# Probability-times-value accumulation of the grouped-query heads: pass structure, PE column tiles and the pacing budget

A Trainium2 kernel in Tile, reviewed for correctness before it was run.

## The reference

~~~python
import math
import jax
import jax.numpy as jnp
from jax import lax
import numpy as np
D_MODEL = 1024
BATCH = 1
SEQ = 2048
DEPTH = 1
GRID_W = 64
CTX_LEN = 256
POOL_GROUPS = 4
POOL_GROUP_DIM = 128
POOL_WIDTH = POOL_GROUPS * POOL_GROUP_DIM
POOL_WINDOWS = (2, 4, 8, 16)
DIFF_HEADS = 4
DIFF_HEAD_DIM = 64
DIFF_WIDTH = DIFF_HEADS * 2 * DIFF_HEAD_DIM
GQA_HEADS = 8
GQA_KV_HEADS = 2
GQA_HEAD_DIM = 64
GQA_GROUP = GQA_HEADS // GQA_KV_HEADS
GQA_WIDTH = GQA_HEADS * GQA_HEAD_DIM
GQA_KV_WIDTH = GQA_KV_HEADS * GQA_HEAD_DIM
N_BRANCHES = 3
BRANCH_WIDTH = 512
IN_SPLITS = (POOL_WIDTH, POOL_WIDTH, DIFF_WIDTH, DIFF_WIDTH, DIFF_WIDTH, DIFF_WIDTH,
             GQA_WIDTH, GQA_KV_WIDTH, GQA_KV_WIDTH, GQA_WIDTH, N_BRANCHES * D_MODEL)
IN_WIDTH = 2 * POOL_WIDTH + 4 * DIFF_WIDTH + 2 * GQA_WIDTH + 2 * GQA_KV_WIDTH + N_BRANCHES * D_MODEL
ROPE_AXIS_DIM = 32
ROPE_BASE = 10000.0
Q_BLOCK = 128
NORM_EPS = 1e-6
kernel_name = "hybrid_pool_diffattn_gqa_diffusion_block"
def _rmsnorm(x, g):
    x32 = x.astype(jnp.float32)
    y = x32 * lax.rsqrt(jnp.mean(x32 * x32, axis=-1, keepdims=True) + NORM_EPS)
    return (y * g.astype(jnp.float32)).astype(x.dtype)
def _rope_tables(n):
    rows = n // GRID_W
    row = jnp.repeat(jnp.arange(rows, dtype=jnp.float32), GRID_W)
    col = jnp.tile(jnp.arange(GRID_W, dtype=jnp.float32), rows)
    inv = jnp.power(ROPE_BASE, -jnp.arange(0, ROPE_AXIS_DIM, 2, dtype=jnp.float32) / ROPE_AXIS_DIM)
    ang_r = row[:, None] * inv[None, :]
    ang_c = col[:, None] * inv[None, :]
    return (jnp.cos(ang_r), jnp.sin(ang_r), jnp.cos(ang_c), jnp.sin(ang_c))
def _rotate(x, cos, sin):
    m = x.shape[-1] // 2
    x1 = x[..., :m].astype(jnp.float32)
    x2 = x[..., m:].astype(jnp.float32)
    cos = cos[:, None, :]
    sin = sin[:, None, :]
    return jnp.concatenate([x1 * cos - x2 * sin, x1 * sin + x2 * cos], axis=-1).astype(x.dtype)
def _rope_2d(x, tables):
    cr, sr, cc, sc = tables
    return jnp.concatenate([_rotate(x[..., :ROPE_AXIS_DIM], cr, sr),
                            _rotate(x[..., ROPE_AXIS_DIM:], cc, sc)], axis=-1)
def _split_proj(p):
    out = []
    o = 0
    for w in IN_SPLITS:
        out.append(p[..., o:o + w])
        o += w
    return out
def _centred_mean_minus_self(u, window):
    n = u.shape[1]
    left = window // 2
    right = window - 1 - left
    u32 = u.astype(jnp.float32)
    cs = jnp.pad(jnp.cumsum(u32, axis=1), ((0, 0), (1, 0), (0, 0)))
    t = jnp.arange(n)
    hi = jnp.minimum(t + right + 1, n)
    lo = jnp.maximum(t - left, 0)
    s = jnp.take(cs, hi, axis=1) - jnp.take(cs, lo, axis=1)
    cnt = (hi - lo).astype(jnp.float32)[None, :, None]
    return (s / cnt - u32).astype(u.dtype)
def _pool_mixer(u, pool_w, pool_scale):
    b, n, _ = u.shape
    ug = u.reshape(b, n, POOL_GROUPS, POOL_GROUP_DIM)
    pooled = jnp.stack([_centred_mean_minus_self(ug[:, :, g], w) for g, w in enumerate(POOL_WINDOWS)], axis=2)
    mixed = jnp.einsum('bngc,gcd->bngd', pooled, pool_w).reshape(b, n, POOL_WIDTH)
    return mixed * pool_scale
def _heads(pieces, diff_q_norm, diff_k_norm, gqa_q_norm, gqa_k_norm, tables):
    b, n, _ = pieces[0].shape
    def prep(t, nh, g):
        t = _rmsnorm(t.reshape(b, n, nh, -1), g)
        return t if tables is None else _rope_2d(t, tables)
    dq = prep(pieces[2], 2 * DIFF_HEADS, diff_q_norm).reshape(b, n, DIFF_HEADS, 2, DIFF_HEAD_DIM)
    dk = prep(pieces[3], 2 * DIFF_HEADS, diff_k_norm).reshape(b, n, DIFF_HEADS, 2, DIFF_HEAD_DIM)
    dv = pieces[4].reshape(b, n, DIFF_HEADS, 2 * DIFF_HEAD_DIM)
    gq = prep(pieces[6], GQA_HEADS, gqa_q_norm).reshape(b, n, GQA_KV_HEADS, GQA_GROUP, GQA_HEAD_DIM)
    gk = prep(pieces[7], GQA_KV_HEADS, gqa_k_norm)
    gv = pieces[8].reshape(b, n, GQA_KV_HEADS, GQA_HEAD_DIM)
    return dq, dk, dv, gq, gk, gv
def _diff_core(q, k, v, lam):
    s = jnp.einsum('bqhcd,bkhcd->bhcqk', q, k).astype(jnp.float32) * (DIFF_HEAD_DIM ** -0.5)
    p = jax.nn.softmax(s, axis=-1)
    a = (p[:, :, 0] - lam * p[:, :, 1]).astype(v.dtype)
    return jnp.einsum('bhqk,bkhe->bqhe', a, v)
def _diff_post(o, diff_subln, lam_init):
    o = _rmsnorm(o, diff_subln) * (1.0 - lam_init)
    return o.reshape(o.shape[:2] + (DIFF_WIDTH,))
def _gqa_core(q, k, v):
    s = jnp.einsum('bqgrd,bkgd->bgrqk', q, k).astype(jnp.float32) * (GQA_HEAD_DIM ** -0.5)
    p = jax.nn.softmax(s, axis=-1).astype(v.dtype)
    return jnp.einsum('bgrqk,bkgd->bqgrd', p, v)
def _query_blocks(q):
    b, n = q.shape[:2]
    q = q.reshape((b, n // Q_BLOCK, Q_BLOCK) + q.shape[2:])
    return jnp.moveaxis(q, 1, 0)
def _merge_blocks(o):
    o = jnp.moveaxis(o, 0, 1)
    return o.reshape((o.shape[0], o.shape[1] * o.shape[2]) + o.shape[3:])
def _merge(pieces, pool_o, diff_o, gqa_o, w_branch, w_out):
    gqa_o = gqa_o.reshape(gqa_o.shape[:2] + (GQA_WIDTH,))
    b0 = pool_o * jax.nn.silu(pieces[1])
    b1 = diff_o * jax.nn.silu(pieces[5])
    b2 = gqa_o * jax.nn.silu(pieces[9])
    g0, g1, g2 = jnp.split(jax.nn.sigmoid(pieces[10]), N_BRANCHES, axis=-1)
    y = g0 * (b0 @ w_branch[0]) + g1 * (b1 @ w_branch[1]) + g2 * (b2 @ w_branch[2])
    return y @ w_out
def _layer(x, xc, c_act, cc_act, rope, lam_init, ctx_out,
           ada_w, ada_b, norm_g, w_in, pool_w, pool_scale,
           diff_q_norm, diff_k_norm, diff_lambda, diff_subln,
           gqa_q_norm, gqa_k_norm, w_branch, w_out):
    shift, scale, gate = jnp.split(c_act @ ada_w + ada_b, 3, axis=-1)
    shift_c, scale_c, gate_c = jnp.split(cc_act @ ada_w + ada_b, 3, axis=-1)
    h = _rmsnorm(x, norm_g) * (1.0 + scale[:, None, :]) + shift[:, None, :]
    hc = _rmsnorm(xc, norm_g) * (1.0 + scale_c) + shift_c
    p = _split_proj(h @ w_in)
    pc = _split_proj(hc @ w_in)
    dq, dk, dv, gq, gk, gv = _heads(p, diff_q_norm, diff_k_norm, gqa_q_norm, gqa_k_norm, rope)
    dqc, dkc, dvc, gqc, gkc, gvc = _heads(pc, diff_q_norm, diff_k_norm, gqa_q_norm, gqa_k_norm, None)
    lam_p = diff_lambda.astype(jnp.float32)
    lam = jnp.exp(jnp.sum(lam_p[0] * lam_p[1])) - jnp.exp(jnp.sum(lam_p[2] * lam_p[3])) + lam_init
    dk_all = jnp.concatenate([dkc, dk], axis=1)
    dv_all = jnp.concatenate([dvc, dv], axis=1)
    gk_all = jnp.concatenate([gkc, gk], axis=1)
    gv_all = jnp.concatenate([gvc, gv], axis=1)
    diff_o = _merge_blocks(lax.map(lambda qb: _diff_core(qb, dk_all, dv_all, lam), _query_blocks(dq)))
    gqa_o = _merge_blocks(lax.map(lambda qb: _gqa_core(qb, gk_all, gv_all), _query_blocks(gq)))
    pool_o = _pool_mixer(p[0], pool_w, pool_scale)
    out = _merge(p, pool_o, _diff_post(diff_o, diff_subln, lam_init), gqa_o, w_branch, w_out)
    x_new = x + gate[:, None, :] * out
    if ctx_out:
        diff_oc = _diff_core(dqc, dkc, dvc, lam)
        gqa_oc = _gqa_core(gqc, gkc, gvc)
        pool_oc = _pool_mixer(pc[0], pool_w, pool_scale)
        out_c = _merge(pc, pool_oc, _diff_post(diff_oc, diff_subln, lam_init), gqa_oc, w_branch, w_out)
        xc = xc + gate_c * out_c
    return x_new, xc
def setup_inputs(seed: int = 0) -> dict:
    key = jax.random.key(seed)
    ks = jax.random.split(key, 18)
    f32 = jnp.float32
    def nrm(k, shape, s):
        return jax.random.normal(k, shape, f32) * s
    def gain(k, shape):
        return 1.0 + 0.02 * jax.random.normal(k, shape, f32)
    return {
        "x": nrm(ks[0], (BATCH, SEQ, D_MODEL), 1.0),
        "c": nrm(ks[1], (BATCH, D_MODEL), 1.0),
        "ctx": nrm(ks[2], (BATCH, CTX_LEN, D_MODEL), 1.0),
        "c_ctx": nrm(ks[3], (D_MODEL,), 1.0),
        "ada_w": nrm(ks[4], (DEPTH, D_MODEL, 3 * D_MODEL), D_MODEL ** -0.5),
        "ada_b": nrm(ks[5], (DEPTH, 3 * D_MODEL), 0.01),
        "norm_g": gain(ks[6], (DEPTH, D_MODEL)),
        "w_in": nrm(ks[7], (DEPTH, D_MODEL, IN_WIDTH), D_MODEL ** -0.5),
        "pool_w": nrm(ks[8], (DEPTH, POOL_GROUPS, POOL_GROUP_DIM, POOL_GROUP_DIM), POOL_GROUP_DIM ** -0.5),
        "pool_scale": gain(ks[9], (DEPTH, POOL_WIDTH)),
        "diff_q_norm": gain(ks[10], (DEPTH, DIFF_HEAD_DIM)),
        "diff_k_norm": gain(ks[11], (DEPTH, DIFF_HEAD_DIM)),
        "diff_lambda": nrm(ks[12], (DEPTH, 4, DIFF_HEAD_DIM), 0.1),
        "diff_subln": gain(ks[13], (DEPTH, 2 * DIFF_HEAD_DIM)),
        "gqa_q_norm": gain(ks[14], (DEPTH, GQA_HEAD_DIM)),
        "gqa_k_norm": gain(ks[15], (DEPTH, GQA_HEAD_DIM)),
        "w_branch": nrm(ks[16], (DEPTH, N_BRANCHES, BRANCH_WIDTH, D_MODEL), BRANCH_WIDTH ** -0.5),
        "w_out": nrm(ks[17], (DEPTH, D_MODEL, D_MODEL), D_MODEL ** -0.5),
    }
def reference(x, c, ctx, c_ctx, ada_w, ada_b, norm_g, w_in, pool_w, pool_scale,
              diff_q_norm, diff_k_norm, diff_lambda, diff_subln, gqa_q_norm, gqa_k_norm,
              w_branch, w_out):
    rope = _rope_tables(x.shape[1])
    c_act = jax.nn.silu(c)
    cc_act = jax.nn.silu(c_ctx)
    xc = ctx
    for l in range(DEPTH):
        lam_init = 0.8 - 0.6 * math.exp(-0.3 * l)
        x, xc = _layer(x, xc, c_act, cc_act, rope, lam_init, l < DEPTH - 1,
                       ada_w[l], ada_b[l], norm_g[l], w_in[l], pool_w[l], pool_scale[l],
                       diff_q_norm[l], diff_k_norm[l], diff_lambda[l], diff_subln[l],
                       gqa_q_norm[l], gqa_k_norm[l], w_branch[l], w_out[l])
    return x
_first_inputs = setup_inputs
def setup_inputs(seed=0):
    import zlib
    import numpy as np
    out = dict(_first_inputs(seed))
    spreads = {}
    factors = {'ctx': 7.485,
     'ada_b': 6.172,
     'norm_g': 6.059,
     'pool_scale': 23.676,
     'diff_q_norm': 8.0,
     'diff_k_norm': 21.736,
     'diff_lambda': 8.0,
     'diff_subln': 64.0,
     'gqa_q_norm': 23.081,
     'gqa_k_norm': 22.488}
    for name, (base, spread) in spreads.items():
        noise = np.random.default_rng([zlib.crc32(name.encode()), seed]).standard_normal(out[name].shape)
        drawn = base * np.exp(spread * noise) if base else spread * noise
        out[name] = jnp.asarray(drawn.astype(out[name].dtype))
    for name, factor in factors.items():
        out[name] = (out[name] * factor).astype(out[name].dtype)
    return out
_narrow_inputs = setup_inputs
def setup_inputs(seed=0):
    out = dict(_narrow_inputs(seed))
    wider = {'pool_scale': 3.46, 'diff_subln': 9.52, 'gqa_q_norm': 6.58, 'gqa_k_norm': 6.45}
    for name, times in wider.items():
        mean = out[name].mean()
        out[name] = (mean + times * (out[name] - mean)).astype(out[name].dtype)
    return out
_drawn_inputs = setup_inputs
def setup_inputs(seed=0):
    import zlib
    import numpy as np
    out = dict(_drawn_inputs(seed))
    spreads = {}
    factors = {}
    for name, (base, spread) in spreads.items():
        noise = np.random.default_rng([zlib.crc32(name.encode()), seed]).standard_normal(out[name].shape)
        drawn = base * np.exp(spread * noise) if base else spread * noise
        out[name] = jnp.asarray(drawn.astype(out[name].dtype))
    for name, factor in factors.items():
        out[name] = (out[name] * factor).astype(out[name].dtype)
    return out
~~~

## The kernel before

This version passed the check below.

Parts that the change does not touch are left out, as marked.

~~~python
import math
from contextlib import ExitStack
import numpy as np
import concourse.bass as bass
import concourse.tile as tile
from concourse import mybir
from concourse.masks import make_identity
from concourse._compat import with_exitstack
F16 = mybir.dt.float16
F32 = mybir.dt.float32
F32R = mybir.dt.float32r
I32 = mybir.dt.int32
AF = mybir.ActivationFunctionType
ALU = mybir.AluOpType
AX = mybir.AxisListType
PSUM = bass.MemoryType.PSUM
DRAM = bass.MemoryType.DRAM
P = 128
D = 1024
KT = D // P
SEQ = 2048
CTX = 256
NTOK = SEQ + CTX
NT = NTOK // P
NCT = CTX // P
GRID_W = 64
EPS = 1e-6
LAM_INIT = 0.8 - 0.6 * math.exp(0.0)
PSC = 4096.0
VTOP = 512.0
HTOP = 8192.0
WTOP = 16384.0
TINY = 2.0 ** -30
CH = 512
NCH = SEQ // CH
HALO = 8
NKT = NTOK // P
SA = 1024
SB = NTOK - SA
ENG = mybir.EngineType
ORDER = {ENG.PE, ENG.DVE, ENG.Activation, ENG.Pool, ENG.SP}
TAIL_UNITS = 12
HEAD_UNITS = 4
QKV_CHUNKS = {"dk": (0, 512), "dv": (512, 512), "gkv": (1024, 256), "dq": (1280, 512), "gq": (1792, 512)}
QKV_ORDER = ('dv', 'dk', 'dq', 'gq', 'gkv')
GAIN = {"dq": 0, "dk": 1, "gq": 2, "gk": 3}
@with_exitstack
def block_kernel(ctx: ExitStack, tc, x, xT, ctxt, cc, ada_w, ada_bT, norm_gT, w_qkv, w_gate, gains,
# ... lines 49 to 52 left out
    cst = ctx.enter_context(tc.tile_pool(name="cst", bufs=1))
    drm = ctx.enter_context(tc.tile_pool(name="drm", bufs=1, space=DRAM))
    def dram(name, shape, dt=F32):
        return drm.tile(list(shape), dt, name=name, tag=name)
# ... lines 57 to 66 left out
    ident = cst.tile([P, P], F32, name="ident")
    make_identity(nc, ident)
    ones = cst.tile([P, 1], F32, name="ones")
    nc.vector.memset(ones, 1.0)
    mhalf = cst.tile([P, 64], F32, name="mhalf")
    nc.vector.memset(mhalf, -0.5)
    shiftT = cst.tile([P, KT, 2], F32, name="shiftT")
    gainT = cst.tile([P, KT, 2], F32, name="gainT")
    gateT = cst.tile([P, KT], F32, name="gateT")
    vscale = cst.tile([P, 2], F32, name="vscale")
    oscale = cst.tile([P, 2], F32, name="oscale")
    neglam = cst.tile([P, 1], F32, name="neglam")
    lscale = cst.tile([P, 1], F32, name="lscale")
    escale = cst.tile([P, 2], F32, name="escale")
    gws = cst.tile([P, 1], F32, name="gws")
    ginv = cst.tile([P, 2], F32, name="ginv")
# ... lines 83 to 93 left out
    shp = ctx.enter_context(tc.tile_pool(name="shp", bufs=1))
    shs = ctx.enter_context(tc.tile_pool(name="shs", bufs=1, space=PSUM))
    ctx.enter_context(tc.manual_schedule(engines=ORDER))
    def s8(name, shape, dt):
        return shp.tile(shape, dt, name=name, tag="s8", bufs=8)
    def raw(name):
        return shp.tile([P, 512], F32, name=name, tag="raw", bufs=4)
    def acc(name):
        return shs.tile([P, 512], F32, name=name, tag="acc", bufs=3)
    def scale_of(pool, top, mx, name):
        n = mx.shape[-1]
        undo = pool.tile([P, n], F32, name=name + "u", tag=name + "u", bufs=2)
        do = pool.tile([P, n], F32, name=name + "d", tag=name + "d", bufs=2)
# ... lines 107 to 111 left out
    LAST = [16 + 8 * br + KT - 1 for br in range(3)]
    cols = [i for i in range(40) if i not in LAST] + LAST
    units = [(c, i) for i in cols for c in range(NCH)]
    gate_raws, gate_split, gate_now = [], [], [None]
    on_act = [True]
    def col_load(n):
        if n < len(cols):
# ... lines 119 to 122 left out
    def col_split(n):
        if n < len(cols):
            w = shp.tile([P, 2, KT, P], F16, name="gws", tag="gwt", bufs=2)
# ... lines 126 to 137 left out
    def gate_unit(u):
# ... lines 139 to 145 left out
        for k in range(KT):
            for b, a in ((0, 0), (0, 1), (1, 0)):
                nc.tensor.matmul(ps, lhsT=w[:, b, k, :], rhs=hT[k][:, a, c * CH:(c + 1) * CH], start=(n == 0),
                                 stop=(n == 3 * KT - 1))
                n += 1
                yield 0.2135
        gt = shp.tile([P, CH], F32, name="gt", tag="gt", bufs=2)
        if i < 4:
# ... lines 154 to 162 left out
    def gates():
        for u in range(len(units)):
            yield from gate_unit(u)
    dense = gates()
    def run_steps(n):
# ... lines 168 to 172 left out
    with tc.tile_pool(name="p1", bufs=1) as sp, tc.tile_pool(name="p1s", bufs=1, space=PSUM) as pp:
        cct = sp.tile([P, KT, 2], F32, name="cct")
        dma(out=cct, in_=cc)
        cth = sp.tile([P, KT, 2], F32, name="cth")
# ... lines 177 to 179 left out
        def ada_product(ps, k, w):
            nc.tensor.matmul(ps[0:2, :], lhsT=cct[:, k, :], rhs=w, start=(k == 0), stop=(k == KT - 1))
        def ada_rows(ps):
            rws = []
            for p in ps:
                rws.append(shp.tile([2, 512], F32, name="adarow", tag="gt", bufs=2))
                nc.scalar.activation(out=rws[-1], in_=p[0:2, :], func=AF.Copy)
            return rws
        def ada_turn(rws):
            tp = acc("adat")
            tpv = tp[:, : 8 * len(rws)].rearrange("p (a b) -> p a b", b=2)
            for b, r in enumerate(rws):
                for i in range(4):
                    nc.tensor.transpose(out=tpv[:, 4 * b + i, :], in_=r[:, i * P:(i + 1) * P],
                                        identity=ident[0:2, 0:2])
            return tpv
        def tpx(name):
            return pp.tile([P, 512], F32, name=name, tag="tpx", bufs=3)
# ... lines 198 to 205 left out
        def xload(g):
            for i in range(3):
                t = 3 * g + i
                xt = sp.tile([P, D], F32, name="xt", tag="xt", bufs=6)
                dma(out=xt, in_=ctxt[t * P:(t + 1) * P, :] if t < NCT else x[(t - NCT) * P:(t - NCT + 1) * P, :])
                xs.setdefault(g, []).append(xt)
        def xnorm(g):
            ss = sp.tile([P, 3], F32, name="ss", tag="ss", bufs=2)
            for i in range(3):
                sq = sp.tile([P, D], F16, name="xsq", tag="xsq", bufs=1)
                nc.scalar.activation(out=sq, in_=xs[g][i], func=AF.Square, accum_out=ss[:, i:i + 1])
                yield
            nc.vector.tensor_scalar(out=ss, in0=ss, scalar1=1.0 / D, scalar2=EPS, op0=ALU.mult, op1=ALU.add)
            rs = sp.tile([P, 3], F32, name="rs", tag="rs", bufs=2)
            nc.gpsimd.tensor_tensor(out=rs, in0=ss, in1=mhalf[:, 0:3], op=ALU.pow)
            for i in range(3):
                yield
                nc.vector.tensor_scalar(out=xs[g][i], in0=xs[g][i], scalar1=rs[:, i:i + 1], scalar2=None, op0=ALU.mult)
        GT = 3 * P
        hC = sp.tile([P, 2, KT, CTX], F16, name="hC")
# ... lines 226 to 232 left out
        def turned_raw(g, k):
            tp = tpx("tpx")
            for i in range(3):
                nc.tensor.transpose(out=tp[:, i * P:(i + 1) * P], in_=xs[g][i][:, k * P:(k + 1) * P], identity=ident)
            return tp
        def turned_tokens(g, k, gain, shift):
            tp = turned_raw(g, k)
            hf = sp.tile([P, GT], F32, name="hf", tag="hf", bufs=4)
# ... lines 241 to 244 left out
        def hfirst():
            for k in range(KT // 2):
                hf0.append(turned_tokens(0, k, gainT, shiftT))
                yield
        def hscaled():
            for k in range(KT // 2):
# ... lines 251 to 253 left out
                for (a, b, d), (_, _, h) in zip(targets(0, k, 1), targets(0, k, 0)):
                    nc.vector.scalar_tensor_tensor(out=d, in0=hf0[k][:, a:b], scalar=hsc[:, 0:1], in1=h, op0=ALU.mult,
                                                   op1=ALU.subtract)
                yield
        def hsecond():
            for k in range(KT // 2, KT):
# ... lines 260 to 263 left out
                for (a, b, d), (_, _, h) in zip(targets(0, k, 1), targets(0, k, 0)):
                    nc.vector.tensor_tensor(out=d, in0=hf[:, a:b], in1=h, op=ALU.subtract)
                yield
        def hmake(g):
            for k in range(KT):
# ... lines 269 to 271 left out
                nc.vector.tensor_tensor(out=lo, in0=hf, in1=hi, op=ALU.subtract)
                yield
        def token_scale():
            hb = sp.tile([P, 2], F32, name="hb")
            nc.vector.tensor_reduce(out=hb[:, 0:1], in_=gainT.rearrange("p k m -> p (k m)"), axis=AX.X, op=ALU.max,
                                    apply_absolute_value=True)
            nc.vector.tensor_reduce(out=hb[:, 1:2], in_=shiftT.rearrange("p k m -> p (k m)"), axis=AX.X, op=ALU.max,
                                    apply_absolute_value=True)
            nc.vector.scalar_tensor_tensor(out=hb[:, 0:1], in0=hb[:, 0:1], scalar=math.sqrt(D), in1=hb[:, 1:2],
                                           op0=ALU.mult, op1=ALU.add)
# ... lines 282 to 287 left out
        vmax = sp.tile([P, 2, NT], F32, name="vmax")
        def qk_chain(ps, nh, gi, t, eps, dst):
            W = nh * 64
            hv = lambda ap: ap[:, :W].rearrange("p (h d) -> p h d", d=64)
            sq = sp.tile([P, 512], F32, name="sq", tag="sq", bufs=1)
            nc.scalar.activation(out=sq[:, :W], in_=ps[:, :W], func=AF.Square)
            s8 = sp.tile([P, 8], F32, name="s8", tag="s8", bufs=4)
# ... lines 295 to 297 left out
            r8 = sp.tile([P, 8], F32, name="r8", tag="r8", bufs=4)
            nc.gpsimd.tensor_tensor(out=r8[:, :nh], in0=s8[:, :nh], in1=mhalf[:, :nh], op=ALU.pow)
            if t >= NCT:
                ab = sp.tile([P, 2, 64], F32, name="ab", tag="ab", bufs=3)
                four = lambda ap: ap.rearrange("p a (s x j) -> p (a s) x j", s=2, x=2)
                for axis, table in ((0, rrow[:, t - NCT]), (1, rcol)):
                    nc.gpsimd.tensor_tensor(out=four(ab)[:, :, axis], in0=table.rearrange("p a (s j) -> p (a s) j", s=2),
                                            in1=four(g4[:, gi])[:, :, axis], op=ALU.mult)
            yield
            nt = sp.tile([P, 512], F32, name="nt", tag="nt", bufs=2)
            nc.vector.tensor_tensor(out=hv(nt), in0=hv(ps), in1=r8[:, :nh].unsqueeze(2).broadcast_to([P, nh, 64]),
                                    op=ALU.mult)
            rt = sp.tile([P, 512], F32, name="rt", tag="rt", bufs=3)
            own = ab[:, 0:1, :] if t >= NCT else g4[:, gi, 0:1, :]
            nc.gpsimd.tensor_tensor(out=hv(rt), in0=hv(nt), in1=own.broadcast_to([P, nh, 64]), op=ALU.mult)
            if t >= NCT:
                m2 = sp.tile([P, 512], F32, name="m2", tag="m2", bufs=2)
                qv = lambda ap: hv(ap).rearrange("p h (s j) -> p h s j", s=2)
                nc.vector.tensor_tensor(
                    out=qv(m2), in0=qv(nt)[:, :, ::-1, :],
                    in1=ab[:, 1:2].rearrange("p o (s j) -> p o s j", s=2).broadcast_to([P, nh, 2, 32]), op=ALU.mult)
            yield
            if t >= NCT:
                nc.vector.tensor_tensor(out=rt[:, :W], in0=rt[:, :W], in1=m2[:, :W], op=ALU.add)
            yield
            npair = W // P
            tp = pp.tile([P, 512], F32, name="tpq", tag="tpq", bufs=2)
            for i in range(npair):
                nc.tensor.transpose(out=tp[:, i * P:(i + 1) * P], in_=rt[:, i * P:(i + 1) * P], identity=ident)
            sp2 = sp.tile([P, 2, 512], F16, name="sp2", tag="sp2", bufs=2)
            nc.scalar.activation(out=sp2[:, 0, :W], in_=tp[:, :W], func=AF.Copy)
# ... lines 329 to 333 left out
        def v_chain(ps, a, n, d, m, t):
            vt = sp.tile([P, 512], F32, name="vt", tag="vt", bufs=2)
            nc.scalar.activation(out=vt[:, :n], in_=ps[:, a:a + n], func=AF.Copy)
            nc.vector.tensor_reduce(out=vmax[:, m, t:t + 1], in_=ps[:, a:a + n], axis=AX.X, op=ALU.max,
                                    apply_absolute_value=True)
            dma(out=d[t], in_=vt[:, :n])
        def value_scales():
            vm = sp.tile([P, 2], F32, name="vm")
            nc.vector.tensor_reduce(out=vm, in_=vmax, axis=AX.X, op=ALU.max)
            nc.vector.tensor_scalar(out=vm, in0=vm, scalar1=1e-20, scalar2=None, op0=ALU.max)
            vma = sp.tile([P, 2], F32, name="vma")
            from concourse import bass_isa
            nc.gpsimd.partition_all_reduce(out_ap=vma, in_ap=vm, channels=P, reduce_op=bass_isa.ReduceOp.max)
            vp2 = sp.tile([P, 2], F32, name="vp2")
# ... lines 348 to 357 left out
        def over_partitions(m, out):
            row = tpx("row")
            nc.tensor.transpose(out=row[0:1, 0:P], in_=m, identity=ident)
            m1 = sp.tile([1, 1], F32, name="m1", tag="m1", bufs=2)
            nc.vector.tensor_reduce(out=m1, in_=row[0:1, 0:P], axis=AX.X, op=ALU.max)
            yield
            every = tpx("every")
            nc.tensor.matmul(every[:, 0:1], lhsT=onerow, rhs=m1, start=True, stop=True)
            nc.vector.tensor_scalar(out=out, in0=every[:, 0:1], scalar1=TINY, scalar2=None, op0=ALU.max)
        def size_of(dst, src):
            junk = sp.tile([P, D], F16, name="junk", tag="xsq", bufs=1)
            nc.scalar.activation(out=junk[:, :src.shape[-1]], in_=src, func=AF.Abs, scale=2.0 ** -24, accum_out=dst)
        def largest(mx, name, scale=2.0 ** 24):
            m = sp.tile([P, 2], F32, name=name, tag="amx", bufs=2)
# ... lines 372 to 375 left out
        def w_load(kind, k):
            off, width = QKV_CHUNKS[kind]
            wr = sp.tile([P, 512], F32, name="wraw", tag="wraw", bufs=8)
            dma(out=wr[:, :width], in_=w_qkv[k * P:(k + 1) * P, off:off + width])
            wraws.setdefault(kind, []).append(wr)
        def w_prepare(kind):
            width = QKV_CHUNKS[kind][1]
            opening = kind == QKV_ORDER[0]
            mx = sp.tile([P, KT], F32, name="wmx", tag="wmx", bufs=2)
            for k in range(KT):
                if opening:
                    nc.vector.tensor_reduce(out=mx[:, k:k + 1], in_=wraws[kind][k][:, :width], axis=AX.X, op=ALU.max,
                                            apply_absolute_value=True)
                else:
                    size_of(mx[:, k:k + 1], wraws[kind][k][:, :width])
                yield
            m = largest(mx, "wm", 1.0 if opening else 2.0 ** 24)
            yield
            yield from over_partitions(m[:, 0:1], m[:, 1:2])
            do, undo = scale_of(sp, WTOP, m[:, 1:2], "ws")
            yield
            weights[kind] = []
            for k in range(KT):
                wr = wraws[kind][k]
                wt = sp.tile([P, 2, 512], F16, name="wt", tag="wt", bufs=16)
# ... lines 401 to 408 left out
                if k % 2:
                    yield
            u = wundo[kind] = sp.tile([P, 1], F32, name="wu" + kind)
            nc.vector.tensor_tensor(out=u, in0=undo, in1=hundo, op=ALU.mult)
            e = weps[kind] = sp.tile([P, 1], F32, name="we" + kind)
            nc.vector.reciprocal(out=e, in_=u)
            nc.vector.tensor_scalar(out=e, in0=e, scalar1=e[:, 0:1], scalar2=EPS, op0=ALU.mult, op1=ALU.mult)
        gmx = sp.tile([P, 40], F32, name="gmx")
        def scan():
            tiles = []
            for i in range(41):
                if i < 40:
                    t = sp.tile([P, D], F32, name="scan", tag="scan", bufs=2)
                    dma(out=t, in_=w_gate[i].rearrange("p k d -> p (k d)"))
                    tiles.append(t)
                if i:
                    size_of(gmx[:, i - 1:i], tiles[i - 1])
                yield
            m = largest(gmx, "gm")
            yield
            yield from over_partitions(m[:, 0:1], m[:, 1:2])
            do, undo = scale_of(sp, WTOP, m[:, 1:2], "gs")
            nc.vector.tensor_scalar(out=gws, in0=do, scalar1=1.0, scalar2=None, op0=ALU.mult)
# ... lines 432 to 437 left out
        def project(kind, width, wt, t):
            ps = acc("qkv")
            n = 0
            for k in range(KT):
                for a, b in ((0, 0), (0, 1), (1, 0)):
                    nc.tensor.matmul(ps[:, :width], lhsT=tokens_of(t, k, a), rhs=wt[k][:, b, :width],
                                     start=(n == 0), stop=(n == 3 * KT - 1))
                    n += 1
# ... lines 446 to 486 left out
        abT = sp.tile([P, 24], F32, name="abT")
        dma(out=abT, in_=ada_bT)
        ngT = sp.tile([P, KT], F32, name="ngT")
        dma(out=ngT, in_=norm_gT)
        rrow = sp.tile([P, SEQ // P, 2, 32], F32, name="rrow")
        rcol = sp.tile([P, 2, 32], F32, name="rcol")
        g4 = sp.tile([P, 4, 2, 64], F32, name="g4")
        dma(out=g4, in_=gains.to_broadcast([P, 4, 2, 64]))
        gm = sp.tile([P, 4], F32, name="gm")
        nc.vector.tensor_reduce(out=gm, in_=g4[:, :, 0, :], axis=AX.X, op=ALU.max, apply_absolute_value=True)
        nc.vector.tensor_scalar(out=gm, in0=gm, scalar1=8.0, scalar2=TINY, op0=ALU.mult, op1=ALU.max)
        qdo, qundo = scale_of(sp, HTOP, gm, "qs")
# ... lines 499 to 502 left out
        onerow = sp.tile([1, P], F32, name="onerow")
        nc.vector.memset(onerow, 1.0)
        gainS = sp.tile([P, KT, 2], F32, name="gainS")
        shiftS = sp.tile([P, KT, 2], F32, name="shiftS")
        lt = sp.tile([P, 4, 64], F32, name="lt")
        dma(out=lt, in_=lam.to_broadcast([P, 4, 64]))
        lp = sp.tile([P, 2, 64], F32, name="lp")
        nc.vector.tensor_tensor(out=lp, in0=lt[:, 0::2, :], in1=lt[:, 1::2, :], op=ALU.mult)
        ls = sp.tile([P, 2], F32, name="ls")
        nc.vector.tensor_reduce(out=ls, in_=lp, axis=AX.X, op=ALU.add)
        nc.scalar.activation(out=ls, in_=ls, func=AF.Exp)
        lv = sp.tile([P, 1], F32, name="lv")
# ... lines 515 to 517 left out
        la = sp.tile([P, 1], F32, name="la")
        nc.vector.tensor_tensor(out=la, in0=lv, in1=neglam, op=ALU.max)
        nc.vector.tensor_scalar(out=la, in0=la, scalar1=1.0, scalar2=None, op0=ALU.max)
        lp2 = sp.tile([P, 1], F32, name="lp2")
# ... lines 522 to 532 left out
        aps = [[acc("ada"), acc("ada")], [pp.tile([P, 512], F32, name="ada", tag="tpq", bufs=2) for _ in range(2)]]
# ... lines 534 to 644 left out
    with tc.tile_pool(name="p2", bufs=1) as sp, tc.tile_pool(name="p2s", bufs=1, space=PSUM) as pp:
        on_act[0] = False
        rows = []
        for n in range(32):
# ... lines 649 to 652 left out
        NR = len(rows)
# ... lines 654 to 658 left out
        def load_keys(key, pair, half):
            kt = keys[key] = sp.tile([P, NTOK], F16, name="kt", tag="kt", bufs=3)
            for s in range(2):
                dma(out=kt[s * 64:(s + 1) * 64, :], in_=kD[pair][s, half * 64:(half + 1) * 64, :])
        def load_queries(key, pair, half, j):
            qt = queries[key] = sp.tile([P, 2, 256], F16, name="qt", tag="qt", bufs=5)
# ... lines 665 to 667 left out
        VC = 3
        def load_values(key, src, c0, n, m, part):
            if part == 0:
                use_up((key[0], key[1] - 1))
                values[key] = sp.tile([P, NKT, 2, n], F16, name="vt", tag="vt" + key[0], bufs=1 if key[0] == "d" else 2)
            vt = values[key][:, part * VC:(part + 1) * VC]
            vr = sp.tile([P, VC, n], F32, name="vr", tag="vr", bufs=2)
            dma(out=vr, in_=src[part * VC:(part + 1) * VC, :, c0:c0 + n].rearrange("k p d -> p k d"))
            def split():
                nc.vector.tensor_scalar(out=vt[:, :, 0, :], in0=vr, scalar1=vscale[:, m:m + 1], scalar2=None,
                                        op0=ALU.mult)
                nc.vector.scalar_tensor_tensor(out=vt[:, :, 1, :], in0=vr, scalar=vscale[:, m:m + 1],
                                               in1=vt[:, :, 0, :], op0=ALU.mult, op1=ALU.subtract)
            return split
        def score_row(i, qt, kt, o, m):
            sa = pp.tile([P, SA], F32, name="sa", tag="sa", bufs=1)
            sb = pp.tile([P, SB], F32, name="sb", tag="sb", bufs=1)
            for k0 in range(0, NTOK, 512):
                k1 = min(k0 + 512, NTOK)
                dst = sa[:, k0:k1] if k0 < SA else sb[:, k0 - SA:k1 - SA]
                for s in range(2):
                    nc.tensor.matmul(dst, lhsT=qt[:, s, o * P:(o + 1) * P], rhs=kt[:, k0:k1], start=(s == 0),
                                     stop=(s == 1))
            nm = sp.tile([P, 4], F32, name="nm", tag="nm", bufs=8)
            nc.vector.tensor_reduce(out=nm[:, 0:1], in_=sa, axis=AX.X, op=ALU.max, negate=True)
            nc.vector.tensor_reduce(out=nm[:, 1:2], in_=sb, axis=AX.X, op=ALU.max, negate=True)
            nc.vector.tensor_scalar(out=nm[:, 0:1], in0=nm[:, 0:1], scalar1=nm[:, 1:2], scalar2=escale[:, m:m + 1],
                                    op0=ALU.min, op1=ALU.mult)
            pt = sp.tile([P, NTOK], F32, name="pt", tag="pt", bufs=4)
# ... lines 697 to 703 left out
        def part(name):
            return sp.tile([P, NTOK], F16, name=name, tag="parts", bufs=4)
# ... lines 706 to 708 left out
        def use_up(key):
            while any(k == key for k, _ in avs):
                finish_first()
        def turn(src, step, a, o):
            if o == 0:
                while a == 0 and len(live) == 2:
                    finish_first()
                if a == 0:
                    live.append(step)
                turned.setdefault(step, []).append(sp.tile([P, NKT, 256], F16, name="th", tag="turned", bufs=4))
            nc.sync.dma_start_transpose(out=turned[step][a][:, :, o * P:(o + 1) * P], in_=src)
        turned, live, avs = {}, [], []
        def diff_row(i, h, j, o, c):
            pt, nm = score_row(i, queries[h, j, c], keys[h, c], o, 0)
            if c == 0:
                first[0] = pt, nm
                at(ahead, i + 1, lambda: inverse_sum(nm, lscale[:, 0:1]))
                return
            p0, n0 = first[0]
            step = (h, j)
            box = {}
            def ratio():
                inverse_sum(nm, lscale[:, 0:1])
                nc.vector.tensor_scalar(out=nm[:, 2:3], in0=nm[:, 3:4], scalar1=n0[:, 2:3], scalar2=neglam[:, 0:1],
                                        op0=ALU.mult, op1=ALU.mult)
            def combine():
                nc.vector.scalar_tensor_tensor(out=p0, in0=pt, scalar=nm[:, 2:3], in1=p0, op0=ALU.mult, op1=ALU.add)
            def high():
                box["hi"] = part("hi")
                nc.scalar.activation(out=box["hi"], in_=p0, func=AF.Copy, scale=n0[:, 3:4])
                turn(box["hi"], step, 0, o)
            def low():
                lo = part("lo")
                nc.vector.scalar_tensor_tensor(out=lo, in0=p0, scalar=n0[:, 3:4], in1=box["hi"], op0=ALU.mult,
                                               op1=ALU.subtract)
                turn(lo, step, 1, o)
            at(ahead, i + 1, ratio)
            at(after, i + 1, combine)
            at(ahead, i + 2, high)
            at(after, i + 2, low)
            if o == 1:
                at(fills, i + 4, lambda: (("d", h), diff_av(h, j, values["d", h], turned.pop(step))))
        def gqa_row(i, h, j, o):
            pt, nm = score_row(i, queries[4 + h, j, 0], keys["g", h // 4], o, 1)
            step = (4 + h, j)
            box = {}
            def high():
                inverse_sum(nm, 1.0 / PSC)
                box["hi"] = part("hi")
                nc.scalar.activation(out=box["hi"], in_=pt, func=AF.Copy, scale=nm[:, 3:4])
                turn(box["hi"], step, 0, o)
            def low():
                lo = part("lo")
                nc.vector.scalar_tensor_tensor(out=lo, in0=pt, scalar=nm[:, 3:4], in1=box["hi"], op0=ALU.mult,
                                               op1=ALU.subtract)
                turn(lo, step, 1, o)
            at(ahead, i + 2, high)
            at(after, i + 2, low)
            if o == 1:
                at(fills, i + 4, lambda: (("g", h // 4), gqa_av(h, j, values["g", h // 4], turned.pop(step))))
        def diff_av(h, j, vt, pts):
            ps = acc("av")
            n = 0
            for v, a in ((0, 0), (1, 0), (0, 1)):
                for k in range(NKT):
                    nc.tensor.matmul(ps[:, :256], lhsT=vt[:, k, v, :], rhs=pts[a][:, k, :], start=(n == 0),
                                     stop=(n == 3 * NKT - 1))
                    n += 1
                    yield 0.107
            live.remove((h, j))
            ot = sp.tile([P, 256], F32, name="ot", tag="ot", bufs=2)
            nc.scalar.activation(out=ot, in_=ps[:, :256], func=AF.Copy, scale=oscale[:, 0:1])
            dma(out=oD[h][:, j * 256:(j + 1) * 256], in_=ot)
            o2 = sp.tile([P, 256], F32, name="o2", tag="o2", bufs=2)
            nc.gpsimd.tensor_tensor(out=o2, in0=ot, in1=ot, op=ALU.mult)
            def square_sum():
                pm = acc("ms")
                nc.tensor.matmul(pm[0:1, :256], lhsT=ones, rhs=o2, start=True, stop=True)
                ms = sp.tile([1, 256], F32, name="ms", tag="o2", bufs=2)
                nc.scalar.activation(out=ms, in_=pm[0:1, :256], func=AF.Copy)
                dma(out=msD[h][:, j * 256:(j + 1) * 256], in_=ms)
            at(after, row_now[0] + 2, square_sum)
        def gqa_av(h, j, vt, pts):
            ps = acc("av")
            n = 0
            for a in range(2):
                for k in range(NKT):
                    nc.tensor.matmul(ps[:, :256], lhsT=vt[:, k, :, :].rearrange("p a d -> p (a d)"),
                                     rhs=pts[a][:, k, :], start=(n == 0), stop=(n == 2 * NKT - 1))
                    n += 1
                    yield 0.107
            live.remove((4 + h, j))
            r0 = (h % 2) * 64
            ot = sp.tile([P, 256], F32, name="ot", tag="ot", bufs=2)
            sh = sp.tile([64, 256], F32, name="sh", tag="o2", bufs=2)
            nc.scalar.activation(out=sh, in_=ps[64:128, :256], func=AF.Copy, scale=oscale[64:128, 1:2])
            nc.vector.scalar_tensor_tensor(out=ot[r0:r0 + 64, :], in0=ps[0:64, :256], scalar=oscale[0:64, 1:2], in1=sh,
                                           op0=ALU.mult, op1=ALU.add)
            dma(out=oD[4 + h // 2][r0:r0 + 64, j * 256:(j + 1) * 256], in_=ot[r0:r0 + 64, :])
        def diff_norm(h):
            rr = sp.tile([P, 16], F32, name="rr", tag="rr", bufs=2)
            dma(out=rr, in_=msD[h].rearrange("o (p t) -> p (o t)", p=P))
            def rest():
                nc.vector.tensor_scalar(out=rr, in0=rr, scalar1=1.0 / P, scalar2=EPS, op0=ALU.mult, op1=ALU.add)
                nc.gpsimd.tensor_tensor(out=rr, in0=rr, in1=mhalf[:, :16], op=ALU.pow)
                dma(out=rD[h].rearrange("o (p t) -> p (o t)", p=P), in_=rr)
            return rest
        fills, first, split_later = {}, {}, []
        def load_part(key, src, c0, n, m, p):
            split_later.append(load_values(key, src, c0, n, m, p))
        for i, (kind, h, j, o, c) in enumerate(rows):
            if o == 0:
                pair = (h, c) if kind == "d" else (4 + h // 2, h % 2)
                key = (h, j, c) if kind == "d" else (4 + h, j, 0)
                at(ahead, i - 3, lambda key=key, pair=pair, j=j: load_queries(key, *pair, j))
            if j == 0 and o == 0:
                if kind == "d":
                    at(ahead, i - 3, lambda h=h, c=c: load_keys((h, c), h, c))
                    if c == 0:
                        for p in range(6):
                            at(ahead, i + 3 + p // 2, lambda h=h, p=p: load_part(("d", h), vD, h * P, P, 0, p))
                        if h:
                            at(ahead, i + 12, lambda h=h: split_later.append(diff_norm(h - 1)))
                elif h % 4 == 0:
                    at(ahead, i - 2, lambda g=h // 4: load_keys(("g", g), 4, g))
                    for p in range(6):
                        at(ahead, i - 2 + p // 2, lambda g=h // 4, p=p: load_part(("g", g), gvD, g * 64, 64, 1, p))
        at(ahead, NR + 5, lambda: split_later.append(diff_norm(3)))
        total = (160 - HEAD_UNITS - TAIL_UNITS) * 24 * 0.2135 + NR * 1.95 + 32 * (54 * 0.107 + 0.45) + 64 * 36 * 0.107
        spent = [0.0]
        row_now = [0]
        for i in range(NR + 7):
            row_now[0] = i
            on_act[0] = i >= NR - 2
            avs += [f() for f in fills.pop(i, ())]
            todo, split_later = split_later, []
            for f in ahead.pop(i, ()):
                f()
            if i == 0:
                run_gates(HEAD_UNITS - 2)
            if i < NR:
                kind, h, j, o, c = rows[i]
                if kind == "d":
                    diff_row(i, h, j, o, c)
                else:
                    gqa_row(i, h, j, o)
                spent[0] += 1.95
            for f in todo + after.pop(i, []):
                f()
            goal = total * (i + 1) / NR if i < NR else spent[0] + 24 * 0.2135 * (i < NR + 4)
            while avs and spent[0] < goal:
                t = next(avs[0][1], None)
                if t is None:
                    avs.pop(0)
                else:
                    spent[0] += t
            while spent[0] < goal:
                t = next(dense, None)
                if t is None:
                    break
                spent[0] += t
        for _, a in avs:
            for _ in a:
                pass
        assert not (ahead or after or fills)
    if stop == 2:
        run_gates(TAIL_UNITS)
    if stop < 3:
        dump()
        return
    with tc.tile_pool(name="p3", bufs=1) as sp, tc.tile_pool(name="p3s", bufs=1, space=PSUM) as pp:
        def acc3(name):
            return pp.tile([P, CH], F32, name=name, tag="acc3", bufs=5)
        PASSES = ((0, 0), (0, 1), (1, 0))
        def split(dst, src):
            nc.scalar.activation(out=dst[0], in_=src, func=AF.Copy)
            nc.vector.tensor_tensor(out=dst[1], in0=src, in1=dst[0].bitcast(F32), op=ALU.subtract)
        def work(name):
            return sp.tile([P, CH], F32, name=name, tag="wk", bufs=6)
        def load(src, name="ld"):
            t = sp.tile([P, CH], F32, name=name, tag="ld", bufs=8)
            dma(out=t, in_=src)
            return t
        seq = [(ph, c, j) for c in range(NCH) for ph in ("m", "o") for j in range(KT)]
        raws, weights, extras = [], [], []
        def w_load(n):
            if n < len(seq):
                ph, _, j = seq[n]
                nk, src = (12, w_br) if ph == "m" else (KT, w_out)
                wr = sp.tile([P, 12, P], F32, name="wr3", tag="wr3", bufs=2)
                dma(out=wr[:, :nk, :], in_=src[j])
                raws.append((wr, nk))
        def w_split(n):
            if n < len(seq):
                wr, nk = raws.pop(0)
                wt = sp.tile([P, 2, 12, P], F32R, name="wt3", tag="wt3", bufs=2)
                split((wt[:, 0, :nk], wt[:, 1, :nk]), wr[:, :nk])
                weights.append(wt)
        def x_load(n):
            if n < len(seq):
                ph, c, j = seq[n]
                if ph == "m":
                    extras.append([load(tD[c][8 * br + j]) for br in range(3)])
                else:
                    r = raw("res")
                    dma(out=r, in_=xT[j * P:(j + 1) * P, c * CH:(c + 1) * CH])
                    extras.append(r)
        def branch_tile(c, br, k):
            if (c, br) not in bts:
                if (3 * c + br) % 4 == 3:
                    bts[c, br] = [s8("bt", [P, 2, 2, CH], F32R) for _ in range(2)]
                else:
                    t = sp.tile([P, 4, 2, CH], F32R, name="bt", tag="bt", bufs=3)
                    bts[c, br] = [t[:, 0:2], t[:, 2:4]]
            return bts[c, br][k // 2][:, k % 2]
        def pool_part(c, g):
            W = CH + 2 * HALO
            win = 2 << g
            u = sp.tile([P, W], F32, name="u", tag="u", bufs=2)
# ... lines 928 to 934 left out
            else:
                nc.vector.memset(u[:, HALO + CH:], 0.0)
            yield
            s = sp.tile([P, W], F32, name="s0", tag="s", bufs=2)
            a, b, d = 1, W, 1
            nc.gpsimd.tensor_tensor(out=s[:, a:b], in0=u[:, a - 1:b - 1], in1=u[:, a:b], op=ALU.add)
            for _ in range(g):
                s2 = sp.tile([P, W], F32, name="s1", tag="s", bufs=2)
                a, b = a + d, b - d
                nc.gpsimd.tensor_tensor(out=s2[:, a:b], in0=s[:, a - d:b - d], in1=s[:, a + d:b + d], op=ALU.add)
                s, d = s2, 2 * d
            yield
            w = work("pl")
            nc.vector.scalar_tensor_tensor(out=w, in0=s[:, HALO:HALO + CH], scalar=1.0 / win,
# ... lines 949 to 955 left out
            pl = sp.tile([P, 2, CH], F32R, name="pl2", tag="pl2", bufs=2)
            split((pl[:, 0], pl[:, 1]), w)
            sg = load(sgD[c][g])
            yield
            ps = acc("mix")
            for n, (a, b) in enumerate(PASSES):
                nc.tensor.matmul(ps, lhsT=pw[:, a, g, :], rhs=pl[:, b, :], start=(n == 0), stop=(n == 2))
            w2 = work("b0")
            nc.vector.scalar_tensor_tensor(out=w2, in0=ps, scalar=psc[:, g:g + 1], in1=sg, op0=ALU.mult, op1=ALU.mult)
            bt = branch_tile(c, 0, g)
            split((bt[:, 0], bt[:, 1]), w2)
        def diff_part(c, h):
            o = load(oD[h][:, c * CH:(c + 1) * CH])
            r = load(rD[h][:, c * CH:(c + 1) * CH].broadcast_to([P, CH]))
            sg = load(sgD[c][4 + h])
            yield
            w = work("b1")
            nc.vector.scalar_tensor_tensor(out=w, in0=o, scalar=sbl[:, 0:1], in1=r, op0=ALU.mult, op1=ALU.mult)
            w2 = work("b1g")
            nc.gpsimd.tensor_tensor(out=w2, in0=w, in1=sg, op=ALU.mult)
            yield
            bt = branch_tile(c, 1, h)
            split((bt[:, 0], bt[:, 1]), w2)
        def gqa_part(c, h):
            o = load(oD[4 + h][:, c * CH:(c + 1) * CH])
            sg = load(sgD[c][8 + h])
            yield
            w = work("b2")
            nc.gpsimd.tensor_tensor(out=w, in0=o, in1=sg, op=ALU.mult)
            yield
            bt = branch_tile(c, 2, h)
            split((bt[:, 0], bt[:, 1]), w)
# ... lines 988 to 1001 left out
        def merge(n, c, j):
# ... lines 1003 to 1005 left out
            for br in range(3):
                ps = acc3("br")
                m = 0
                for k in range(4):
                    for a, b in PASSES:
                        nc.tensor.matmul(ps, lhsT=wb[:, a, 4 * br + k, :], rhs=branch_tile(c, br, k)[:, b],
                                         start=(m == 0), stop=(m == 11))
                        m += 1
# ... lines 1014 to 1027 left out
        def finish(n, c, j):
# ... lines 1029 to 1032 left out
            for k in range(KT):
# ... lines 1034 to 1040 left out
                for a, b in PASSES:
                    nc.tensor.matmul(ps, lhsT=wo[:, a, k, :], rhs=ys[c, k // 2][:, k % 2, b, :], start=(m == 0),
                                     stop=(m == 3 * KT - 1))
                    m += 1
            nc.vector.scalar_tensor_tensor(out=r, in0=ps, scalar=gateT[:, j:j + 1], in1=r, op0=ALU.mult, op1=ALU.add)
            dma(out=out[j * P:(j + 1) * P, c * CH:(c + 1) * CH], in_=r)
        pse = sp.tile([P, 4, 16], F32, name="pse")
        dma(out=pse, in_=pool_edge)
        psc = sp.tile([P, 4], F32, name="psc")
        dma(out=psc, in_=pool_scaleT)
        sbl = sp.tile([P, 1], F32, name="sbl")
        dma(out=sbl, in_=sublnT)
        pwr = sp.tile([P, 4, P], F32, name="pwr", tag="ld", bufs=8)
        dma(out=pwr, in_=pool_w)
        pw = sp.tile([P, 2, 4, P], F32R, name="pw")
# ... lines 1056 to 1141 left out
def kernel(**inputs):
# ... lines 1143 to 1145 left out
    arrays, args = {}, {}
    nc = _bacc.Bacc("TRN2", target_bir_lowering=False, num_devices=1, dynamic_dma_scratch_size=4096)
    ins = make_inputs(inputs)
    for name, a in ins.items():
        arrays[f"in_{name}"] = a
        args[name] = nc.dram_tensor(f"in_{name}", a.shape, mybir.dt.from_np(a.dtype), kind="ExternalInput").ap()
    args["out"] = nc.dram_tensor("out_dram", (D, SEQ), F32, kind="ExternalOutput").ap()
# ... lines 1153 to 1157 left out
~~~

## The change

The grouped-query value product ran 36 full-width matmuls per step: the high and low halves of the probabilities, each against the high and low halves of the values side by side. The new version keeps the high-probability pass and drops the negligible low-times-low product. The low-probability pass uses only the high values, 64 columns wide, with even key tiles accumulating into PSUM partitions 0-63 and odd ones into 64-127, so that two matmuls can share the PE array. The existing final add of the two halves completes the sum, and the pacing total is lowered to match.

~~~diff
--- before.py
+++ after.py
@@ -789,15 +789,17 @@
                 dma(out=msD[h][:, j * 256:(j + 1) * 256], in_=ms)
             at(after, row_now[0] + 2, square_sum)
         def gqa_av(h, j, vt, pts):
             ps = acc("av")
-            n = 0
-            for a in range(2):
-                for k in range(NKT):
-                    nc.tensor.matmul(ps[:, :256], lhsT=vt[:, k, :, :].rearrange("p a d -> p (a d)"),
-                                     rhs=pts[a][:, k, :], start=(n == 0), stop=(n == 2 * NKT - 1))
-                    n += 1
-                    yield 0.107
+            for k in range(NKT):
+                nc.tensor.matmul(ps[:, :256], lhsT=vt[:, k, :, :].rearrange("p a d -> p (a d)"),
+                                 rhs=pts[0][:, k, :], start=(k == 0), stop=False, skip_group_check=True)
+                yield 0.107
+            for k in range(0, NKT, 2):
+                for b in range(2):
+                    nc.tensor.matmul(ps[b * 64:(b + 1) * 64, :256], lhsT=vt[:, k + b, 0, :], rhs=pts[1][:, k + b, :],
+                                     start=False, stop=(k == NKT - 2), skip_group_check=True)
+            yield 9 * 0.107 + 0.2
             live.remove((4 + h, j))
             r0 = (h % 2) * 64
             ot = sp.tile([P, 256], F32, name="ot", tag="ot", bufs=2)
             sh = sp.tile([64, 256], F32, name="sh", tag="o2", bufs=2)
@@ -833,9 +835,9 @@
                     at(ahead, i - 2, lambda g=h // 4: load_keys(("g", g), 4, g))
                     for p in range(6):
                         at(ahead, i - 2 + p // 2, lambda g=h // 4, p=p: load_part(("g", g), gvD, g * 64, 64, 1, p))
         at(ahead, NR + 5, lambda: split_later.append(diff_norm(3)))
-        total = (160 - HEAD_UNITS - TAIL_UNITS) * 24 * 0.2135 + NR * 1.95 + 32 * (54 * 0.107 + 0.45) + 64 * 36 * 0.107
+        total = (160 - HEAD_UNITS - TAIL_UNITS) * 24 * 0.2135 + NR * 1.95 + 32 * (54 * 0.107 + 0.45) + 64 * (27 * 0.107 + 0.2)
         spent = [0.0]
         row_now = [0]
         for i in range(NR + 7):
             row_now[0] = i
~~~

## The check

The check is the build for the chip, then a run in the instruction-level simulator with its race detector on. The run must end, and the outputs must be finite and agree with the reference within bounds. The ways it can end:

A. it passes
B. a data race: two accesses to the same memory (SBUF, PSUM or DRAM) that nothing orders, a PSUM bank conflict among them
C. a semaphore race: a wait that different increments can meet, or an increment or clear that is not ordered with a wait and can change what the wait sees
D. deadlock or hang: instructions wait on each other for ever, whether the build finds the cycle, the simulator stops, or the run times out
E. NaN or inf turns up in an output or on the way
F. wrong values: finite, but they differ from the reference by more than the check allows
G. a read of memory that was never written or still holds another tile's data, or an access out of bounds
H. the build refuses the kernel: no space, an operand or instruction that the hardware rules do not allow, or a check of the builder such as low-precision accumulation
I. the chip stops the program with an error

## The review, before the run

**Algebra.** `vt[:, k, :, :].rearrange("p a d -> p (a d)")` puts Vhi in output rows 0-63 and Vlo in rows 64-127.
- After the first loop, the rows hold ΣPhi·Vhi and ΣPhi·Vlo.
- The second loop adds Plo·Vhi of even key tiles to rows 0-63 and of odd key tiles to rows 64-127.
- The unchanged epilogue scales both halves by `oscale[..., 1:2]` and adds them, so where each Plo·Vhi term lands does not matter.
- NKT is 2304/128 = 18, which is even. `k + b` covers 0..17 once each and never reaches 18.
- The lost Plo·Vlo term is about 2^-22 of the product. `diff_av` already omits the same term.

**PSUM written bits.** This is the main risk.
- `acc` tiles are [128, 512] F32, one whole bank each, so no other group shares the zero region.
- `start=(k == 0)` occurs once, with 128 output rows. It clears all four quadrants and sets the bits of columns 0-255 in all of them.
- Every later matmul has `start=False`, so both halves accumulate. A second `start` on a half would have cleared the first pass's bits there, and there is none.
- The Trainium skill page on PSUM says the last-matmul flag has no effect on the chip. Each half still gets `stop=True` at k = 16.
- The group opens on 128 rows and closes on two sets of 64, which a group check could reject. Every matmul in it carries `skip_group_check=True`.

**Column tiles.**
- Output slices start at partitions 0 and 64, both legal column positions for a 64-wide tile. No explicit tile position is passed; the skill's tensor engine page derives the column tile from the output's start partition.
- Both operands span 128 partitions from 0, so all matmuls use the same row range. The PSUM page allows different column tiles to write disjoint partitions of one bank; the forbidden case is different row tiles.
- Matmuls complete in program order, so the full-width pass precedes both halves.

**Shapes.** `vt[:, k + b, 0, :]` is [128, 64] fp16 and unit-step. `pts[1][:, k + b, :]` is [128, 256]. The output is [64, 256] F32. All agree.

**Readers of the accumulator.** ACT reads `ps[64:128, :256]`, last written by the final matmul (k=16, b=1). DVE reads `ps[0:64, :256]` and also needs `sh` from ACT. Tile tracks both dependencies and serialises different engines' accesses to the same bank of one tile. No read can meet a PE write.

**Operand lifetime.** `turn` appends the high tile and then the low one. `low` runs at i+2, and the fill pops the pair at i+4. `live.remove` still follows the last matmul, so the limit of two live steps against `bufs=4` holds. `use_up` still drains consumers before new values load.

**Generator and pacing.** The 18 half-width matmuls are emitted before one `yield`; the next resume runs the epilogue.
- Cost per step is 18·0.107 + 9·0.107 + 0.2 = 3.089, exactly the new term in `total`.
- `total` falls from about 1683 to 1634, or 6.38 per row over 256 rows. That leaves 4.43 after the 1.95 for scores.
- For eight rows holding one diff step and two grouped-query steps, 35.5 is available and the value products use about 12, so the gate generator still advances.
- The gate work left for phase 3 is the same up to rounding. The lump of 1.16 is absorbed because `goal` is absolute while i < NR. After that, 3.09 fits within 5.124.

**Slots and deadlock.** `acc` has three slots. At most a gate unit, one value product and a square sum compete for them, as before. No tile is added, and program order per engine changes only in the grouped-query step's own matmuls and in where value products and gate work fall between the score rows.

**Least trust:** the half-partition `start=False` matmuls continuing a group opened on 128 partitions, since they rely on the builder and simulator accepting the inferred column tile and the skipped group check. By the written-bits rules, the values are right.

Chances: A 85%, B 3%, C 1%, D 2%, E 1%, F 3%, G 1%, H 4%, I 0%.

Forecast: A.

## The result

The version passed the check. It also gave the right result on a Trainium2 chip.

## Which parts matter

Each of these was run through the same check:

- the change without its part at lines 793 to 799 (from `n = 0`) of the kernel before: passed the check
- the change without its part at lines 837 to 837 (from `total = (160 - HEAD_UNITS - TAIL_UNITS) * 24 * 0.2135 + NR * 1.95 + 32`) of the kernel before: passed the check

## Why

**The accumulator.** `ps = acc("av")` is a [P, 512] F32 tile, which is one whole 2 KiB bank. Only one matmul of the step carries a true start: `start=(k == 0)` in the first loop, on `ps[:, :256]`.

By the written-bits rules on the PSUM page of the Trainium skill, that matmul clears the bits over all four quadrants of the bank. It also sets them for columns 0-255 on all 128 partitions. The 17 remaining high-pass matmuls and all 18 low-pass ones have no start and find those bits set, so each adds.

The low pass writes `ps[b * 64:(b + 1) * 64, :256]`. These are quadrants 0-1 or 2-3 of the same bank and the same columns, so no output falls on an element whose bit is clear.

A small slip here would have been `start=(k == 0)` in the second loop.
- For `b` = 0 it would clear and overwrite rows 0-63, losing ΣPhi·Vhi, which is nearly the whole answer.
- For `b` = 1 it would lose only ΣPhi·Vlo, an error of the order of fp16 rounding and much harder to see.

**The split of key tiles.** Even tiles go to rows 0-63 and odd tiles to rows 64-127. The unchanged epilogue moves rows 64-127 into `sh` with `oscale[64:128, 1:2]` and adds them to `ps[0:64, :256]` scaled by `oscale[0:64, 1:2]`. The sum is therefore the same wherever a Plo·Vhi term lands.

NTOK = 2304 gives NKT = 18. `range(0, NKT, 2)` with `k + b` visits 0 to 17 once each, and an odd NKT would have stepped past the end. Index 0 in `vt[:, k + b, 0, :]` matters too: index 1 would have kept the tiny product and lost the first-order one.

**The dropped product.** The old loop also formed Plo·Vlo. Each low half is at most about 2^-11 of its element in normal fp16 range, so the term is at most about 2^-22 of its product there. `diff_av` already leaves it out with `((0, 0), (1, 0), (0, 1))`. The check's bounds accepted the result.

**Order.** The step's matmuls are all on PE, and both readers of `ps` come after the second loop in the generator. Tile derives the waits of ACT and DVE from those accesses. `low` is queued for i + 2 and the fill for i + 4, so `pts[1]` exists when the generator is made.

**Pacing.** The step now yields 18·0.107 + 9·0.107 + 0.2 = 3.089, which is the new term in `total`. Each part alone also passed. With only one of them present, the budget is off by 64·(3.852 − 3.089), about 48.8, or roughly nine and a half gate units by the code's own weights. Agreement between the two is therefore not needed for this check; `total` decides when gate work is emitted.

**Not settled.** No run shows the code without `skip_group_check=True`, so whether the simulator needs it is not run. Nothing shown tells whether the two halves overlap on the array, how much time is saved, or how much error margin remains.

## On a chip

A simulator pass alone leaves open whether 64-row matmuls without a start continue a 128-row accumulation on silicon as they do in the simulator. Here the version also gave the right result on a Trainium2 chip, which closes that for the run made. This rests on that chip result and the code; no timing of this version is shown.

## The review in hindsight

The review forecast A and was right. The deciding step was counting the starts: "`start=(k == 0)` occurs once, with 128 output rows", followed by the observation that this sets the bits of columns 0-255 in all quadrants. With the note that the epilogue adds the two halves, that closes the most likely route to wrong values.

It gave its least trust to the builder accepting the half-partition matmuls. That was a sensible place, since nothing printed settles it, and the check accepted them.

The pacing argument was correct in its numbers, as far as the printed lines allow a recount. The runs with one part left out add that the check tolerates a budget that differs from the work by this much. The slot count for `acc` names a gate unit as a holder, although its allocation lies in lines left out. The change adds no `acc` call and alters only how the existing ones interleave with gate work, and the check found no deadlock.

## What to carry to other kernels

When an accumulation opened by a single starting matmul is continued with narrower outputs that are all meant to add to what that matmul wrote, as here, check that it covers every partition and column written later (not just the quadrant, since an unwritten partition of a written quadrant keeps stale data with its bit set), and that until the sum is read no later matmul starts again, and no PE transpose of 1- or 2-byte elements writes, in those quadrants of that bank. When partial sums are spread over partition halves, find the line that adds the halves and check that each index is visited once. Where a compensated product drops the low-times-low term, check that both first-order cross terms remain and that the error bound allows the loss.
